# A change to a kernel

A Trainium2 kernel in Tile. Each change is traced through the code before it is run; then its result is given, and at the end why.

## The inputs

From the reference program:

~~~python
D_MODEL = 1024
BATCH = 1
SEQ = 1024
DEPTH = 1
D_MIX = D_MODEL
SB_HEAD_DIM = 64
SB_WIDTH = D_MIX // 2
SB_HEADS = SB_WIDTH // SB_HEAD_DIM
GDN_HEAD_DIM = 128
GDN_WIDTH = D_MIX - SB_WIDTH
GDN_HEADS = GDN_WIDTH // GDN_HEAD_DIM
CONV_WIDTH = 4
CHUNK = 64
BLOCK_Q = 128
EPS = 1e-6
IN_SPLITS = (SB_WIDTH, SB_WIDTH, SB_WIDTH, SB_WIDTH,
             GDN_WIDTH, GDN_WIDTH, GDN_WIDTH, GDN_WIDTH,
             GDN_HEADS, GDN_HEADS)
D_IN = sum(IN_SPLITS)
kernel_name = "hybrid_stickbreak_gated_deltanet_block"
_drawn_inputs = setup_inputs
def setup_inputs(seed: int = 0) -> dict:
    key = jax.random.key(seed)
    ks = jax.random.split(key, 10)
    f32 = jnp.float32
    x = jax.random.normal(ks[0], (BATCH, SEQ, D_MODEL), f32)
    norm1_w = 1.0 + 0.02 * jax.random.normal(ks[1], (DEPTH, D_MODEL), f32)
    w_in = jax.random.normal(ks[2], (DEPTH, D_MODEL, D_IN), f32) * D_MODEL ** -0.5
    sb_norm_w = 1.0 + 0.02 * jax.random.normal(ks[3], (DEPTH, SB_HEAD_DIM), f32)
    gdn_conv_w = jax.random.normal(ks[4], (DEPTH, CONV_WIDTH, 3 * GDN_WIDTH), f32) * CONV_WIDTH ** -0.5
    gdn_A_log = jnp.log(jax.random.uniform(ks[5], (DEPTH, GDN_HEADS), f32, 1.0, 16.0))
    dt = jnp.exp(jax.random.uniform(ks[6], (DEPTH, GDN_HEADS), f32, float(np.log(1e-3)), float(np.log(1e-1))))
    gdn_dt_bias = dt + jnp.log(-jnp.expm1(-dt))
    gdn_norm_w = 1.0 + 0.02 * jax.random.normal(ks[7], (DEPTH, GDN_HEAD_DIM), f32)
    w_out = jax.random.normal(ks[8], (DEPTH, D_MIX, D_MODEL), f32) * D_MIX ** -0.5
    final_norm_w = 1.0 + 0.02 * jax.random.normal(ks[9], (D_MODEL,), f32)
    return {"x": x, "norm1_w": norm1_w, "w_in": w_in, "sb_norm_w": sb_norm_w,
            "gdn_conv_w": gdn_conv_w, "gdn_A_log": gdn_A_log, "gdn_dt_bias": gdn_dt_bias,
            "gdn_norm_w": gdn_norm_w, "w_out": w_out, "final_norm_w": final_norm_w}
def setup_inputs(seed=0):
    import zlib
    import numpy as np
    out = dict(_drawn_inputs(seed))
    spreads = {}
    factors = {'norm1_w': 3.154, 'sb_norm_w': 6.45, 'gdn_norm_w': 7.69, 'final_norm_w': 2.846}
    for name, (base, spread) in spreads.items():
        noise = np.random.default_rng([zlib.crc32(name.encode()), seed]).standard_normal(out[name].shape)
        drawn = base * np.exp(spread * noise) if base else spread * noise
        out[name] = __import__('jax').numpy.asarray(drawn.astype(out[name].dtype))
    for name, factor in factors.items():
        out[name] = (out[name] * factor).astype(out[name].dtype)
    return out
~~~

## The kernel

This version passes the check below. Parts that the changes do not touch are left out, as marked.

~~~python
import heapq
from contextlib import ExitStack
import numpy as np
import concourse.bass as bass
import concourse.tile as tile
from concourse import mybir
from concourse.masks import make_identity
F32 = mybir.dt.float32
F32R = mybir.dt.float32r
I32 = mybir.dt.int32
AF = mybir.ActivationFunctionType
ALU = mybir.AluOpType
AX = mybir.AxisListType
P = 128
T = 1024
D = 1024
NB = T // P
NK = D // P
SBH = 8
SBD = 64
GH = 4
# ... lines 22 to 28 stand in the diff
def _rsqrt(V, pool, y, a, n, tag):
    u = pool.tile([P, n], F32, tag=tag, name=tag) if pool else tag
    V.tensor_scalar(y.bitcast(I32), a.bitcast(I32), -0.5, float(0x5F3759DF), ALU.mult, ALU.add)
    for _ in range(3):
        V.scalar_tensor_tensor(u, y, -0.5, y, ALU.mult, ALU.mult)
        V.tensor_tensor(u, u, a, ALU.mult)
        r = V.scalar_tensor_tensor(y, u, 1.5, y, ALU.add, ALU.mult)
    return r
def _rsqrt1(V, y, a, h, u):
    V.tensor_scalar(y.bitcast(I32), a.bitcast(I32), -0.5, float(0x5F3759DF), ALU.mult, ALU.add)
    V.tensor_scalar(h, a, -0.5, None, ALU.mult)
    for _ in range(3):
        V.scalar_tensor_tensor(u, y, h, y, ALU.mult, ALU.mult)
        V.scalar_tensor_tensor(y, u, 1.5, y, ALU.add, ALU.mult)
class Op:
    def __init__(self, eng, ins, cost, prio, seq, table):
        self.eng, self.ins, self.cost, self.prio, self.seq, self.table = eng, ins, cost, prio, seq, table
        self.waits, self.ready, self.end, self.users, self.followers, self.begun = 0, 0.0, None, [], [], False
        self.port, self.urgent = False, False
class Region:
    def __init__(self, shape, space, before):
        self.free = int(np.prod(shape[1:]))
        self.space = space
        n = 1 if space == bass.MemoryType.PSUM else 4 * self.free if space == "SB" else -(-self.free * shape[0] // 16)
        self.writer = np.full(n, -1, np.int64)
        self.mark = np.zeros(n, bool)
        self.reads, self.ops, self.before, self.prev, self.held = [], [], before, None, False
# ... lines 56 to 74 left out
    def __init__(self, ck, pool, space="SB", before=()):
        self.ck, self.pool, self.space, self.before = ck, pool, space, list(before)
        self.slots, self.all, self.last = {}, [], {}
# ... lines 78 to 83 left out
        slots = self.slots.setdefault(key, [])
        before = list(self.before)
# ... lines 86 to 91 left out
        self.last[key] = r
        slots.append(r)
        self.all.append(r)
        self.ck.regions[t.tensor.name] = r
        return t
    def room(self, tag, bufs):
        slots = self.slots.get(tag, ())
        return len(slots) < bufs or any(r.idle(self.ck.now) for r in slots)
    def ops(self):
        return [o for r in self.all for o in r.ops]
class Model:
    def __init__(self, engines):
        self.now, self.events, self.seq = 0.0, [], 0
        self.regions = {}
        self.heads = {e: [] for e in "VAGS"}
        self.busy = {e: False for e in "VAGS"}
        self.order = {e: [] for e in "VAGS"}
        self.pe, self.pe_busy, self.pe_began, self.table, self.dma = [], False, 0.0, None, 0.0
        self.prio, self.pe_rows = 0, 128
        self.held = {"V": 0.0, "G": 0.0}
        self.soon, self.eager, self.urgent = {e: {} for e in "VAGS"}, True, False
        for e, real in engines.items():
            setattr(self, e, Recorder(self, e, real))
# ... lines 115 to 117 left out
    def hold(self, held, *tiles):
        for t in tiles:
            self.regions[t.tensor.name].held = held
# ... lines 121 to 124 left out
    def record(self, eng, ins, outs, inputs, cost, table):
# ... lines 126 to 181 left out
        elif not op.waits:
# ... lines 183 to 196 left out
        u.ready = max(u.ready, t)
# ... lines 198 to 202 left out
    def finish(self, op):
        op.end = self.now
        for u in op.users:
            self.wake(u, op.end + self.hop(op, u))
        self.at(op.end + HOPS.get(op.eng + "P", 320), lambda: None)
# ... lines 208 to 212 left out
    def start(self, eng):
# ... lines 214 to 228 left out
        if op.port:
            wait = max(0.0, self.held["G" if eng == "V" else "V"] - self.now)
# ... lines 231 to 260 left out
    def __init__(self, model, eng, real):
        self.model, self.eng, self.real = model, eng, real
# ... lines 263 to 279 left out
    if eng == "V" and name in ("tensor_scalar", "tensor_copy") and outs[0].space != bass.MemoryType.PSUM and outs[0].shape[-1] % 2 == 0:
# ... lines 281 to 289 left out
def cost(eng, name, args, kw):
# ... lines 291 to 313 left out
        return 127 + 0.912 * n
    if name == "tensor_reduce":
        n = size(args[1])
# ... lines 317 to 322 stand in the diff
        self.waits, self.gate = [], None
    def ready(self, ck):
        if self.gate and not self.gate():
            return False
        return all(o.end is not None and o.end + HOPS.get(o.eng + "P", 320) <= ck.now for o in self.waits)
def interleave(ck, room, streams):
    while streams:
        now = []
        if not ck.pe:
            free = room()
# ... lines 333 to 340 left out
        ck.prio = s.other
# ... lines 342 to 354 left out
def block(tc, xT_d, x_d, n1_d, wE_d, wC_d, conv_d, alog_d, dtb_d, mixw_d, wo_d, fnw_d, out_d):
    nc = tc.nc
    ck = Model({"V": nc.vector, "A": nc.scalar, "G": nc.gpsimd, "P": nc.tensor, "S": nc.sync})
    V, A, G, TE, S = ck.V, ck.A, ck.G, ck.P, ck.S
    with ExitStack() as top:
        top.enter_context(tc.manual_schedule(engines={mybir.EngineType.PE}))
        def open_pool(name, space="SB", ctx=top, before=(), **kw):
            if space != "SB":
                kw["space"] = getattr(bass.MemoryType, space)
            return Pool(ck, ctx.enter_context(tc.tile_pool(name=name, bufs=1, **kw)), space, before)
        cst = open_pool("cst")
        dr = open_pool("dr", bass.MemoryType.DRAM)
        ps = open_pool("ps", bass.MemoryType.PSUM)
        def pst(tag, bufs):
            return ps.tile([P, 512], F32, tag=tag, bufs=bufs, name=tag)
        pp = lambda: pst("pp", 2)
        pc = lambda: pst("pc", 1)
        pz = lambda: pst("pz", 4)
        po = lambda: pst("po", 1)
        step = cst.tile([P, 512], F32, name="step")
        ident = step[:, 384:512]
        sel = cst.tile([P, P], F32, name="sel")
        conv = sel[:, 2:50].rearrange("p (a b) -> p a b", b=4)
        n1, mixw, rstd, rs8, ns8, al2 = [sel[:, 50 + 8 * i:58 + 8 * i] for i in range(6)]
        alog, dtb = al2[:, 0:GH], al2[:, GH:]
        rbc = cst.tile([P, T], F32, name="rbc")
# ... lines 381 to 385 left out
        rsg = cst.tile([P, GH, NB], F32, name="rsg")
# ... lines 387 to 392 left out
        v_s = dr.tile([NB, P, SBH, 2, SBD], F32R, name="v_s")
        gate_s = dr.tile([NK, P, T], F32, name="gate_s")
        o_s = dr.tile([4, P, T], F32, name="o_s")
        ss_s = dr.tile([4, 4, 2, 256], F32, name="ss_s")
        rs_s = dr.tile([4, 4, 2, 256], F32, name="rs_s")
        og_s = dr.tile([NB, P, GH, P], F32, name="og_s")
        cum_s = dr.tile([2, GH, NB, P], F32, name="cum_s")
        dt_s = dr.tile([GH, 2, P, 4, P], F32, name="dt_s")
        xd0 = dr.tile([32, 32], F32, name="xd0")
# ... lines 402 to 410 stand in the diff
        class Columns:
            def __init__(self, e):
                self.e, self.raw, self.hl = e, [], []
            def load(self):
                ck.prio, prio = WEIGHTS, ck.prio
                for u in range(2):
                    r = pr.tile([P, 512], F32, tag="wer", bufs=2, name="wer")
# ... lines 418 to 420 left out
            def split(self):
                ck.prio, prio = WEIGHTS, ck.prio
                r = self.raw[len(self.hl)]
                h = pr.tile([P, 4, P], F32R, tag="weh", bufs=3, name="weh")
                l = pr.tile([P, 4, P], F32R, tag="wel", bufs=3, name="wel")
                hf = h.rearrange("p k e -> p (k e)")
                A.activation(hf, r, AF.Copy)
                G.tensor_tensor(l.rearrange("p k e -> p (k e)"), r, hf.bitcast(F32), ALU.subtract)
                self.hl.append((h, l))
                ck.prio = prio
        def mm3(out, lh, ll, rh, rl, start, stop):
            TE.matmul(out, lh, rh, start=start, stop=False)
            TE.matmul(out, lh, rl, start=False, stop=False)
            TE.matmul(out, ll, rh, start=False, stop=stop)
        sm = at_.tile([P, 384], F32, tag="sg2", name="sm")
        ones, triu = [at_.tile([P, P * n], F32, tag=f"sg{n - 1}", name="one")[:, 0:P] for n in (1, 2)]
        ga = sm[:, 0:64].rearrange("p (b e) -> p b e", e=8)
# ... lines 438 to 441 left out
        G.affine_select(triu, ones, pattern=[[1, P]], compare_op=ALU.is_ge, fill=0.0, base=0, channel_multiplier=-1)
        def sums(tags):
            n = 3 - len(tags)
            t = [at_.tile([P, n, 512], F32R, tag=tag, bufs=bufs, name="xt") for tag, bufs in tags]
            return t[0][:, 0, :], t[-1][:, n - 1, :]
        rows = [("kh", 1), ("kl", 1), ("q2", 1), ("v2a", 2), ("v2a", 2), ("cc", 2), ("cc", 2), ("sg7", 1)]
        xt = {"2": [sums(t) for t in [[("ah", 2), ("al", 2)], [("ah", 2), ("al", 2)], [("sg6", 1), ("sg5", 1)], [("sg4", 1), ("sg3", 1)]]]}
        lower, upper = slice(0, 512), slice(512, T)
# ... lines 450 to 456 left out
            w = (pr if last else s0).tile([P, 264], F32, **(dict(tag="wel", bufs=3) if last else dict(tag="w", bufs=7)), name="w")
# ... lines 458 to 462 left out
        raw, cols0 = {}, {}
        korder = (0, 4, 1, 5, 2, 6, 3, 7)
        for k in korder:
# ... lines 466 to 473 left out
            if k > 3:
                A.activation(r[:, upper], r[:, upper], AF.Copy, scale=n1k)
                A.activation(xh[:, k, lower], r[:, lower], AF.Copy, scale=n1k)
# ... lines 477 to 483 stand in the diff
                bs = slice(b * P, (b + 1) * P)
                mm3(qp[b][:, 0:264], xh[:, k, bs], xl[:, k, bs], cols0[k][:, 0, :], cols0[k][:, 1, :], k == 0, k == 7)
        S.dma_start(alog, alog_d.partition_broadcast(P))
        S.dma_start(dtb, dtb_d.partition_broadcast(P))
        for b in range(6, NB):
            bs = slice(b * P, (b + 1) * P)
            for k in korder:
                mm3(qp[b][:, 0:264], xh[:, k, bs], xl[:, k, bs], cols0[k][:, 0, :], cols0[k][:, 1, :], k == 0, k == 7)
        for b in range(NB):
            tag, bufs = rows[b]
            xr = at_.tile([P, T], F32, tag=tag, bufs=bufs, name="xr")
# ... lines 495 to 500 left out
        ck.prio = RSTD
        V.tensor_scalar(ssx, ssx, 1.0 / D, EPS, ALU.mult, ALU.add)
        _rsqrt(V, None, rstd, ssx, NB, ux)
        ck.prio = 0
# ... lines 505 to 539 left out
            dg = at_.tile([P, 2, P], F32, tag="oe", bufs=2, name="dg")
# ... lines 541 to 551 left out
                pt = pr.tile([P, 264], F32, tag="weh", bufs=3, name="vr")
# ... lines 553 to 555 left out
        ck.eager = False
# ... lines 557 to 573 left out
        gd = open_pool("gd", ctx=gdn_ctx, before=s0.ops())
        gi, xinv = [], []
        def inverse_tiles():
            s1_ctx.close()
            gi.append(open_pool("gi", ctx=gdn_ctx, before=s1.ops(), side="right"))
# ... lines 579 to 583 left out
        flags = {"v0": True}
        gst = {}
# ... lines 586 to 623 left out
            cs = at_.tile([P, 2 * P], F32, tag="oe", bufs=2, name="cs")
# ... lines 625 to 644 left out
                lo = pr.tile([P, 512], F32R, tag="kt", bufs=2, name="kt")
                kt = lo.bitcast(F32)
                first(V.tensor_tensor, kt, pt, rbc[:, hs], ALU.mult)
                hi = pr.tile([P, 512], F32R, tag="sqh", bufs=1, name="sqh")
# ... lines 649 to 653 left out
        def q_evac(i):
            def evac(pt, half):
                hs = slice(half * 512, (half + 1) * 512)
                hi = pr.tile([P, 512], F32R, tag="sqh", bufs=1, name="sqh")
                lo = pr.tile([P, 512], F32R, tag="kt", bufs=2, name="kt")
                first(A.activation, hi, pt, AF.Copy)
                first(V.tensor_tensor, lo, pt, hi.bitcast(F32), ALU.subtract)
                S.dma_start(qk_s[i, 0, :, hs].bitcast(F32), hi.bitcast(F32))
                return S.dma_start(qk_s[i, 1, :, hs].bitcast(F32), lo.bitcast(F32))
            return evac
        gate7 = []
        def z_evac(i):
# ... lines 666 to 671 stand in the diff
                A.activation(zs, zt, AF.Sigmoid)
                r = G.tensor_tensor(zt, zt, zs, ALU.mult)
                if i == NK - 1:
                    gate7.append(zt)
                    return r
                return S.dma_start(gate_s[n, :, hs], zt)
# ... lines 678 to 714 left out
            def __init__(self, names):
                self.names = names
                self.evacs, self.hl, self.a, self.s = [], [], [], None
# ... lines 718 to 733 left out
            def sums(self):
                if self.s is None:
                    ck.prio, prio = BANK, ck.prio
                    a11, a12, a21, a22 = self.a
                    s1, s2 = self.s = [gd.tile([P, 512], F32, tag="at", bufs=2, turn=True, name="ws") for _ in range(2)]
                    ck.hold(True, s1, s2)
                    V.tensor_tensor(s1, a21, a22, ALU.add)
                    V.tensor_tensor(s2, a11, s1, ALU.subtract)
                    V.tensor_tensor(a21, a21, a11, ALU.subtract)
                    self.src = [a11, s2, a12, a21, a22, s1, s2]
                    ck.prio = prio
# ... lines 745 to 751 left out
                h = pr.tile([P, 4, P], F32R, tag="weh", bufs=3, name="weh")
                l = pr.tile([P, 4, P], F32R, tag="wel", bufs=3, name="wel")
# ... lines 754 to 787 left out
            def split(nxt, n):
                while nxt and len(nxt[1].hl) < n:
                    nxt[1].split()
# ... lines 791 to 898 left out
        def until(name):
            yield lambda: name in flags
            yield flags[name]
# ... lines 902 to 1010 left out
            at = gd.tile([P, 4, P], F32, tag="at", bufs=2, turn=True, name="at")
# ... lines 1012 to 1040 left out
            br = gi[0].tile([P, 32, 32], F32, tag="br", name="br")
# ... lines 1042 to 1061 left out
            wc = gi[0].tile([P, 8, 32], F32, tag="wc", name="wc")
# ... lines 1063 to 1115 left out
        def gdn_chain(h, g):
# ... lines 1117 to 1122 left out
            for j in range(4):
# ... lines 1124 to 1140 left out
                if c < NB - 1:
# ... lines 1142 to 1146 left out
                    else:
                        t_s = V.scalar_tensor_tensor(s_new, s_prev, gsc["egl"][:, h, c:c + 1], ds, ALU.mult, ALU.add)
                    yield None if pend else t_s
                if pend:
                    yield pend.pop()()
                def out(c=c, j=j, s_in=s_prev, vr=vr):
                    ob = pz()[:, 0:P]
# ... lines 1154 to 1160 stand in the diff
                    return t_s
                pend.append(out)
                if c < NB - 1:
# ... lines 1164 to 1166 left out
            gst[h]["state"] = s_prev
        hd = {}
        ccs = []
        def attention():
            yield lambda: "dec" in flags and "sums" in flags
            for i in range(2):
                ccs.append(at_.tile([P, T + 1], F32, tag="cc", bufs=2, name="cc"))
# ... lines 1174 to 1176 left out
                kh = at_.tile([P, T], F32R, tag="kh", name="kh")
                kl = at_.tile([P, T], F32R, tag="kl", name="kl")
                q2 = at_.tile([P, T], F32R, tag="q2", name="q2")
                v2 = at_.tile([P, NB, P], F32R, tag="v2a", bufs=2, name="v2a")
# ... lines 1181 to 1241 left out
                    ah = at_.tile([P, 512], F32R, tag="ah", bufs=2, name="ah")
                    al = at_.tile([P, 512], F32R, tag="al", bufs=2, name="al")
# ... lines 1244 to 1258 left out
                    oe = at_.tile([P, 2 * P], F32, tag="oe", bufs=2, turn=True, name="oe")
# ... lines 1260 to 1285 left out
        def factors():
            for heads, sums, quarters in ((slice(0, 3), "23", range(4)), (3, "32", range(3)), (3, "33", range(3, 4))):
# ... lines 1288 to 1290 left out
                pieces = lambda d: (d[heads, quarters[0]:quarters[-1] + 1].rearrange("p h t -> (p h t)") if heads == 3
                                    else d[heads].rearrange("j p h t -> (j p h t)")).rearrange("(q f) -> q f", f=m)
                yield S.dma_start(ss, pieces(ss_s))
                ck.urgent = True
                _rsqrt(V, None, rs, ss, m, us)
                ck.urgent = False
                r = S.dma_start(pieces(rs_s), rs)
                for j in range(3) if sums == "23" else [3]:
# ... lines 1299 to 1463 stand in the diff
                tc.add_manual_dep(b.ins, a.ins.name, order, reason="order")
def kernel(x, norm1_w, w_in, sb_norm_w, gdn_conv_w, gdn_A_log, gdn_dt_bias, gdn_norm_w, w_out, final_norm_w):
    import numpy as np
    import concourse.bacc as bacc
    from concourse.bass_utils import run_bass_kernel_spmd
    arrays = layout(x, norm1_w, w_in, sb_norm_w, gdn_conv_w, gdn_A_log, gdn_dt_bias, gdn_norm_w, w_out, final_norm_w)
    nc = bacc.Bacc("TRN2", target_bir_lowering=False, num_devices=1, dynamic_dma_scratch_size=1024)
    args = [nc.dram_tensor(n, a.shape, mybir.dt.from_np(a.dtype), kind="ExternalInput").ap() for n, a in arrays.items()]
    args.append(nc.dram_tensor("out", (T, D), F32, kind="ExternalOutput").ap())
# ... lines 1473 to 1486 left out
    mixw = np.stack([np.concatenate([sbw, sbw])] * 4 + [np.asarray(gdn_norm_w)[0]] * 4, axis=1)
# ... lines 1488 to 1490 left out
~~~

## The check

Each version is built for the chip and then run in the instruction-level simulator with its race detector on. The run must end, and the outputs must be finite and agree with the reference within bounds. A version can fail by a data race, a semaphore race, a deadlock, NaN or inf, wrong values, a read of memory that it has not written, or a refusal by the build. The simulator fills memory that was never written with NaN and refuses most reads of bytes that still belong to an earlier tile. Tile gives a tile its slot at its first write; tiles of one tag take their slots in the order in which the code first writes them, while other ready work may be reordered; a deadlock over slots is found when the kernel is built.

## Change 1, to the kernel above

~~~diff
--- before.py
+++ after.py
@@ -22,7 +22,7 @@
 EPS = 1e-6
 ORDER = "a0+a1 G01+G00 a2+a3 k0+k1 G02 G1 k2 G2 k3 G3 z0 z1 z2 z3 z4 z5 z6 z7".split()
 WINDOWS = 6
-OUT_WEIGHTS, DELTA, WEIGHTS, COMBINED, LATE, BANK, SPLIT, RSTD, WINDOW, OUTPUT, RESULT, DECAYS = -1, 0, 2, 3, 0.5, 5, 4, -0.5, 10, 12, 20, 25
+OUT_WEIGHTS, DELTA, WEIGHTS, COMBINED, LATE, BANK, SPLIT, RSTD, WINDOW, OUTPUT, RESULT, DECAYS, SUMS, SCALES, PIECES = -1, 0, 2, 3, 0.5, 5, 4, -0.5, 10, 12, 20, 25, 22, 21, 11
 HOPS = {"AV": 124, "AG": 145, "AA": 130, "VV": 124, "VA": 150, "VG": 200, "GV": 118, "GA": 150, "GG": 125, "PA": 156, "PV": 127,
         "PG": 156, "AP": 320, "VP": 320, "GP": 320, "SP": 970, "PS": 156}
 PORT = 60
@@ -317,6 +317,13 @@
     if name == "tensor_tensor_scan":
         return 60 + 2.09 * n
     return (130 if name in ("scalar_tensor_tensor", "tensor_scalar") and isinstance(args[2], bass.AP) else 69) + 1.04 * n
+class Halves:
+    def __init__(self, tiles):
+        self.tiles = tiles
+    def __getitem__(self, at):
+        p, k, cols = at
+        n = cols.start // 512
+        return self.tiles[n][p, k, cols.start - 512 * n:cols.stop - 512 * n]
 class Stream:
     def __init__(self, gen, prio, other):
         self.gen, self.prio, self.other = gen, prio, other
@@ -402,9 +409,10 @@
         at_ = open_pool("att", side="right")
         proj_ctx = top.enter_context(ExitStack())
         pr = open_pool("pr", side="right")
-        px = open_pool("px", ctx=proj_ctx, side="right")
-        xh = px.tile([P, NK, T], F32R, name="xh")
-        xl = px.tile([P, NK, T], F32R, name="xl")
+        pxu = open_pool("pxu", ctx=proj_ctx, side="right")
+        low_ctx = top.enter_context(ExitStack())
+        pxl = open_pool("pxl", ctx=low_ctx, side="right")
+        xh, xl = [Halves([p.tile([P, NK, 512], F32R, name=f"x{n}") for p in (pxl, pxu)]) for n in "hl"]
         s0_ctx, s1_ctx = [top.enter_context(ExitStack()) for _ in range(2)]
         s0 = open_pool("s0", ctx=s0_ctx)
         s1 = open_pool("s1", ctx=s1_ctx, side="right")
@@ -477,7 +485,7 @@
                 A.activation(xh[:, k, upper], r[:, upper], AF.Copy)
                 V.scalar_tensor_tensor(xl[:, k, lower], r[:, lower], n1k, xh[:, k, lower].bitcast(F32), ALU.mult, ALU.subtract)
                 V.tensor_tensor(xl[:, k, upper], r[:, upper], xh[:, k, upper].bitcast(F32), ALU.subtract)
-            for hs in () if k > 3 else (slice(0, T),) if k else (slice(0, 256), slice(256, 512), upper):
+            for hs in () if k > 3 else (lower, upper) if k else (slice(0, 256), slice(256, 512), upper):
                 A.activation(xh[:, k, hs], r[:, hs], AF.Copy, scale=n1k)
                 V.scalar_tensor_tensor(xl[:, k, hs], r[:, hs], n1k, xh[:, k, hs].bitcast(F32), ALU.mult, ALU.subtract)
             for b in range(6):
@@ -666,6 +674,8 @@
             n = (i + 4) % NK
             def evac(pt, half):
                 hs = slice(half * 512, (half + 1) * 512)
+                if i == NK - 1:
+                    ck.prio = LATE - 0.1
                 zt = pr.tile([P, 512], F32, tag="kt", bufs=2, name="zt")
                 first(V.tensor_tensor, zt, pt, rbc[:, hs], ALU.mult)
                 zs = pr.tile([P, 512], F32, tag="sqh", bufs=1, name="zs")
@@ -1154,7 +1164,12 @@
                     if c > 0:
                         TE.matmul(ob, kq[:, j, 1, :], s_in, start=True, stop=False)
                     TE.matmul(ob, at[:, j, :], vr, start=(c == 0), stop=True)
-                    oe = gi[0].tile([P, P], F32, tag="goe", name="goe")
+                    if h < GH - 1:
+                        oe = gi[0].tile([P, P], F32, tag="goe", name="goe")
+                    else:
+                        if c == 0:
+                            gst["oe"] = gi[0].tile([P, NB, P], F32, tag="br", name="goe")
+                        oe = gst["oe"][:, c, :]
                     A.activation(oe, ob, AF.Copy)
                     S.dma_start(og_s[c, :, h, :], oe)
                     A.activation(ob, ob, AF.Square, accum_out=ssg[:, h, c:c + 1])
@@ -1299,165 +1314,358 @@
                     for p in quarters:
                         flags[f"c{j}{2 * p}."] = flags[f"c{j}{2 * p + 1}."] = r
                 yield
-        wts = {}
+        ready, done, slots, xres, xraw = {}, set(), [], {}, {}
+        wmat, wready = {}, {}
+        f32 = lambda ap: ap.bitcast(F32)
         pools = {}
-        def wo_raw(k):
-            pool, tag, bufs = {4: (pools[0], "wor", 1), 5: (pools[0], "xr", 1), 6: (pools[0], "mh", 1), 7: (pools[0], "ml", 1),
-                               0: (at_, "v2a", 2), 1: (at_, "kh", 1), 2: (at_, "sg7", 1), 3: (at_, "v2a", 2)}[k]
-            r = pool.tile([P, D], F32, tag=tag, bufs=bufs, name="wor")
-            wts[k] = r
-            return S.dma_start(r, wo_d[k * P:(k + 1) * P, :])
-        def wo_split(k):
-            w, pool = wts[k], pools[k < 4]
-            wh, wl = [pool.tile([P, D], F32R, name=f"wo{n}{k}") for n in "hl"]
-            A.activation(wh, w, AF.Copy, scale=mixw[:, k:k + 1])
-            wts[k] = (wh, wl, V.scalar_tensor_tensor(wl, w, mixw[:, k:k + 1], wh.bitcast(F32), ALU.mult, ALU.subtract))
+        last_window, last_pair = f"s{SBH - 1}{NB - 1}", f"e{SBH - 1}{NB // 2 - 1}"
+        two = lambda ap: ap.rearrange("p (c n) -> p c n", c=2)
+        def quadrant(name, hi, lo, part=None):
+            for k in range(4) if part is None else part:
+                wmat[name, k] = (hi[:, k, :], lo[:, k, :])
         def out_weights():
             yield lambda: "g" in flags
             gdn_ctx.close()
-            pools[0] = open_pool("f0", before=gd.ops() + gi[0].ops())
-            flags["pool0"] = True
-            raws = [wo_raw(k) for k in range(4, NK)]
-            for k in range(4, NK):
-                yield raws[k - 4]
-                wo_split(k)
+            f0 = pools[0] = open_pool("f0", before=gd.ops() + gi[0].ops())
+            raws, todo = [], []
+            LOWS = {"T1": V, "T2": V, "T3": V, "T4": V}
+            wdh, wdl = [f0.tile([P, 4, D], F32R, name=f"wd{n}") for n in "hl"]
+            def row(k, pool=f0, tag="raw", bufs=6):
+                w = pool.tile([P, D], F32, tag=tag, bufs=bufs, name="wor")
+                ck.hold(True, w)
+                ck.prio = OUT_WEIGHTS
+                S.dma_start(w, wo_d[k * P:(k + 1) * P, :])
+                ck.prio = SCALES
+                r = A.activation(w, w, AF.Copy, scale=mixw[:, k:k + 1])
+                ck.prio = OUT_WEIGHTS
+                return w, r
+            def half(w):
+                return w[:, lower], w[:, upper]
+            def split_row(w, h, l, prio):
+                ck.prio = prio
+                A.activation(h, w, AF.Copy)
+                return V.tensor_tensor(l, w, h.bitcast(F32), ALU.subtract)
+            for k in range(4):
+                w = f0.tile([P, D], F32, tag="raw", bufs=6, turn=True, name="wor")
+                raws.append((w, S.dma_start(w, wo_d[(4 + k) * P:(5 + k) * P, :])))
+            for k, (w, r) in enumerate(raws):
+                yield r
+                sc = mixw[:, 4 + k:5 + k]
+                A.activation(wdh[:, k], w, AF.Copy, scale=sc)
+                wready["11", k] = wready["12", k] = V.scalar_tensor_tensor(wdl[:, k], w, sc, f32(wdh)[:, k], ALU.mult, ALU.subtract)
             flags["wo"] = True
-            yield lambda: f"s{SBH - 1}{NB - 1}" in flags
-            for k in (0, 1):
-                wo_raw(k)
+            for n, hs in ((1, lower), (2, upper)):
+                quadrant(f"1{n}", wdh[:, :, hs], wdl[:, :, hs])
+            wa = [row(k)[0] for k in (2, 3, 0, 1)]
+            yield lambda: last_window in flags
+            def pieces(k, tags):
+                h, l = [at_.tile([P, D], F32R, tag=tag, bufs=bufs, name="wa") for tag, bufs in tags]
+                w = wa[(2, 3, 0, 1).index(k)]
+                ck.prio = PIECES
+                A.activation(h, w, AF.Copy)
+                r = V.tensor_tensor(l, w, f32(h), ALU.subtract)
+                for n, hs in ((1, lower), (2, upper)):
+                    wmat[f"2{n}", k], wready[f"2{n}", k] = (h[:, hs], l[:, hs]), r
+                if k > 1:
+                    ck.hold(False, w)
+            def sums(w, u):
+                ck.prio = SUMS
+                (b11, b12), (b21, b22) = half(w), half(u)
+                for d, a, b, op in ((b11, b12, b11, ALU.subtract), (b12, b12, b22, ALU.subtract), (b22, b11, b22, ALU.subtract), (b21, b21, b22, ALU.add)):
+                    V.tensor_tensor(d, a, b, op)
+                return {"T2": b22, "T1": b11, "T3": b12, "T4": b21}
+            pieces(2, (("kh", 1), ("kl", 1)))
+            pieces(3, (("cc", 2), ("cc", 2)))
+            yield lambda: last_pair in flags
+            pieces(0, (("q2", 1), ("sg7", 1)))
+            pieces(1, (("v2a", 2), ("v2a", 2)))
+            for tags in (((at_, "ah", 2), (at_, "al", 2)),) * 2 + (((at_, "sg3", 1), (at_, "sg4", 1)), ((at_, "sg5", 1), (at_, "sg6", 1))):
+                slots.append([pool.tile([P, 512], F32R, tag=tag, bufs=bufs, name="mo") for pool, tag, bufs in tags])
             flags["late"] = True
-            yield lambda: f"e{SBH - 1}{NB // 2 - 1}" in flags
-            for k in (2, 3):
-                wo_raw(k)
+            wd = []
+            for k in range(2):
+                yield lambda: f0.room("raw", 6)
+                wd.append((row(4 + k)[0], wa[2 + k]))
+                t = sums(*wd[k])
+                todo.append((k, t))
+            flags["w0"] = True
+            def split_sums(k, t, *names):
+                ck.prio = SUMS
+                for name in names:
+                    h, l = wmat[name, k]
+                    A.activation(h, t[name], AF.Copy)
+                    wready[name, k] = LOWS[name].tensor_tensor(l, t[name], f32(h), ALU.subtract)
+            yield lambda: "z7.0" in flags
+            low_ctx.close()
+            f1 = open_pool("f1", before=pxl.ops())
+            for n in (2, 1):
+                quadrant(f"T{n}", *[f1.tile([P, 4, 512], F32R, name=f"wt{n}{m}") for m in "hl"])
+            for name in ("T2", "T1"):
+                for k in range(2):
+                    split_sums(*todo[k], name)
             yield lambda: "proj" in flags
             proj_ctx.close()
-            pools[1] = open_pool("f1", before=px.ops(), side="right")
-            for k in range(4):
-                ck.prio = LATE if k else OUT_WEIGHTS
-                wo_split(k)
-            fnw = wts["fnw"] = pools[1].tile([P, D], F32, name="fnw")
-            S.dma_start(fnw, fnw_d.partition_broadcast(P))
-            flags["fnw"] = True
-        ready = {}
+            f2 = open_pool("f2", before=pxu.ops(), side="right")
+            for n in (3, 4):
+                quadrant(f"T{n}", *[f2.tile([P, 4, 512], F32R, name=f"wt{n}{m}") for m in "hl"])
+            ck.prio = OUT_WEIGHTS
+            for tags in ((("weh", 3), ("wel", 3)),) * 3:
+                slots.append([pr.tile([P, 512], F32R, tag=tag, bufs=bufs, name="mp") for tag, bufs in tags])
+            xres["junk"], xres["fnw"] = pr.tile([P, 512], F32, tag="wer", bufs=2, name="junk"), two(rbc)
+            S.dma_start(rbc, fnw_d.partition_broadcast(P))
+            flags["end"] = True
+            for k in range(2):
+                split_sums(*todo[k], "T3", "T4")
+                ck.hold(False, *wd[k])
+            for k in range(2, 4):
+                pair = []
+                for n in (4 + k, k):
+                    yield lambda: f0.room("raw", 6)
+                    pair.append(row(n))
+                wd.append([p[0] for p in pair])
+                yield [p[1] for p in pair]
+                t = sums(*wd[k])
+                split_sums(k, t, "T2", "T1", "T3", "T4")
+                ck.hold(False, *wd[k])
+            flags["ts"] = True
+        def use(b, g):
+            if b < 2:
+                return 2 * (1 - g) + b
+            return 2 * b + 1 - g
+        def free(i):
+            return i % 7 < len(slots) and (i < 7 or i - 7 in done)
+        def slot(i):
+            return slots[i % 7]
+        def residual():
+            for b in range(NB):
+                yield lambda: ("w0" if b < 2 else "ts") in flags and "t33" in flags and pools[0].room("raw", 6)
+                x = pools[0].tile([P, D], F32, tag="raw", bufs=6, name="xr")
+                ck.hold(True, x)
+                S.dma_start(x, x_d[b * P:(b + 1) * P, :])
+                ready["x", b] = two(x)
+                xraw[b] = x
         def mixed_delta():
             for b in range(NB):
-                yield lambda: "wo" in flags and "rsg" in flags and "z3" in flags and (b < 2 or "late" in flags and f"e{SBH - 1}{NB // 2 - 1}" in flags) and (b < 3 or "fnw" in flags and f"m{b - 3}" in flags)
-                fi = pools[0]
-                mx = fi.tile([P, 512], F32, **(dict(tag="wor") if b % 3 == 2 else dict(tag="mx", bufs=2, turn=True)), name="mx")
-                gt = (at_.tile([P, 4, P], F32, tag="sg4", name="gt") if b % 3 == 2 else fi.tile([P, 4, P], F32, tag="gt", bufs=2, turn=True, name="gt"))
+                yield lambda: "wo" in flags and "rsg" in flags and "z3" in flags and pools[0].room("gt", 2) and (b < 2 or "t33" in flags) and (b < 2 or f"m{b - 2}" in flags)
+                mx = pools[0].tile([P, 512], F32, tag="mx", bufs=2, turn=True, name="mx")
+                gt = pools[0].tile([P, 512], F32, tag="gt", bufs=2, name="gt")
+                ck.hold(True, gt)
                 S.dma_start(mx, og_s[b].rearrange("p h d -> p (h d)"))
-                S.dma_start(gt, gate_s[4:8, :, b * P:(b + 1) * P].rearrange("k e t -> e k t"))
+                S.dma_start(gt.rearrange("p (k t) -> p k t", k=4), gate_s[4:8, :, b * P:(b + 1) * P].rearrange("k e t -> e k t"))
                 for g in range(GH):
                     gs = slice(g * P, (g + 1) * P)
                     r = A.activation(mx[:, gs], mx[:, gs], AF.Copy, scale=rsg[:, g, b:b + 1])
                 ready["mx", b] = (mx, gt)
-                flags[f"mx{b}1"] = r
+                flags[f"mx{b}"] = r
+        def load_attention():
+            for b in range(NB):
+                bs = slice(b * P, (b + 1) * P)
+                yield lambda: all(f"c{j}{b}." in flags for j in range(4)) and "wo" in flags and pools[0].room("oa", 2) and (b < 2 or f"l{b - 2}" in flags)
+                rb = pools[0].tile([P, 4, P], F32, tag="rb", bufs=2, turn=True, name="rb")
+                oa = pools[0].tile([P, 512], F32, tag="oa", bufs=2, name="oa")
+                ck.hold(True, oa)
+                for u in range(2):
+                    S.dma_start(rb[64 * u:64 * u + 64], rs_s[:, b // 2, u, (b % 2) * P:(b % 2) * P + P].unsqueeze(0).to_broadcast([SBD, 4, P]))
+                S.dma_start(oa.rearrange("p (j t) -> p j t", j=4), o_s[:, :, bs].rearrange("j r t -> r j t"))
+                ready["lo", b] = (oa, rb)
         def mixed_attention():
             for b in range(NB):
                 bs = slice(b * P, (b + 1) * P)
-                yield lambda: all(f"c{j}{b}." in flags for j in range(4)) and "z6" in flags and (b < 2 or f"l{b - 2}" in flags)
-                oa, rb, ga = [pools[0].tile([P, n, P], F32, tag=t, bufs=2, turn=True, name=t) for t, n in (("oa", 4), ("rb", 4), ("ga", 3))]
-                S.dma_start(oa, o_s[:, :, bs].rearrange("j r t -> r j t"))
-                for u in range(2):
-                    S.dma_start(rb[64 * u:64 * u + 64], rs_s[:, b // 2, u, (b % 2) * P:(b % 2) * P + P].unsqueeze(0).to_broadcast([SBD, 4, P]))
-                S.dma_start(ga, gate_s[0:3, :, bs].rearrange("k e t -> e k t"))
-                G.tensor_tensor(rb[:, 0:3, :], rb[:, 0:3, :], ga, ALU.mult)
+                yield lambda: ("lo", b) in ready and ("z7" if b % 2 else "z6") in flags
+                oa, rb = ready["lo", b]
+                for k0, n, tag in ((0, 2, "sg1"), (2, 1, "sg0")) if b % 2 else ((0, 3, "sg2"),):
+                    ga = at_.tile([P, n, P], F32, tag=tag, name="ga")
+                    S.dma_start(ga, gate_s[k0:k0 + n, :, bs].rearrange("k e t -> e k t"))
+                    G.tensor_tensor(rb[:, k0:k0 + n, :], rb[:, k0:k0 + n, :], ga, ALU.mult)
                 yield lambda: ("z7" if b >= 4 else "z7.0") in flags
                 ready["oa", b] = (oa, rb)
-                flags[f"oa{b}0"] = G.tensor_tensor(rb[:, 3, :], rb[:, 3, :], gate7[b // 4][:, (b % 4) * P:(b % 4) * P + P], ALU.mult)
-        def halves():
-            return [(0, 1), (1, 1), (0, 0), (1, 0)] + [(b, g) for b in range(2, NB) for g in (1, 0)]
+                flags[f"oa{b}"] = G.tensor_tensor(rb[:, 3, :], rb[:, 3, :], gate7[b // 4][:, (b % 4) * P:(b % 4) * P + P], ALU.mult)
+        def split(i, src, eng):
+            h, l = slot(i)
+            A.activation(h, src, AF.Copy)
+            ready[i] = eng.tensor_tensor(l, src, f32(h), ALU.subtract)
+        def plain():
+            return [(0, 1), (1, 1), (0, 0), (1, 0), (2, 1), (2, 0), (3, 1), (3, 0)]
         def prepare():
-            for b, g in halves():
-                bs = slice(b * P, (b + 1) * P)
+            def delta(b, out=None):
+                yield from until(f"mx{b}")
+                mx, gt = ready["mx", b]
+                yield lambda: ps.room("pz", 4)
+                tp = pz()
+                ck.hold(out is None, tp)
+                for j in range(4):
+                    TE.transpose(tp[:, j * P:(j + 1) * P], mx[:, j * P:(j + 1) * P], ident)
+                flags[f"m{b}"] = True
+                V.tensor_tensor(tp if out is None else out, tp, gt, ALU.mult)
+                return tp
+            def heads(b):
+                yield from until(f"oa{b}")
+                oa, rb = ready["oa", b]
+                V.tensor_tensor(oa, oa, rb.rearrange("p j t -> p (j t)"), ALU.mult)
+                flags[f"l{b}"] = True
+                return oa
+            for b, g in plain():
+                src = yield from (delta if g else heads)(b)
+                yield lambda: free(use(b, g))
+                split(use(b, g), src, V)
+                ck.hold(False, src)
                 if g:
-                    yield from until(f"mx{b}1")
-                    mx, gt = ready["mx", b]
-                    yield lambda: b == 0 or "late" in flags and (b < 2 or f"f{b - 2}" in flags)
-                    pool = (pools[0], at_)[b % 2]
-                    xr = pool.tile([P, D], F32, **(dict(tag="cc", bufs=2) if b % 2 else dict(tag="xr")), name="xr")
-                    S.dma_start(xr, x_d[bs, :])
-                    mh = pool.tile([P, NK, P], F32R, tag=("mh", "kl")[b % 2], name="mh")
-                    ml = pool.tile([P, NK, P], F32R, tag=("ml", "q2")[b % 2], name="ml")
-                    ready[b] = (mh, ml, xr)
-                    tp = pz()
-                    for j in range(4):
-                        TE.transpose(tp[:, j * P:(j + 1) * P], mx[:, j * P:(j + 1) * P], ident)
-                else:
-                    yield from until(f"oa{b}0")
-                    oa, rb = ready["oa", b]
-                mh, ml, xr = ready[b]
-                hv, lv = [t[:, 4 * g:4 * g + 4, :].rearrange("p k t -> p (k t)") for t in (mh, ml)]
-                fv = pools[0].tile([P, 512], F32, tag="mf", bufs=2, name="mf")
-                if g:
-                    V.tensor_tensor(fv, tp, gt.rearrange("p k t -> p (k t)"), ALU.mult)
-                    flags[f"m{b}"] = True
-                else:
-                    V.tensor_tensor(fv, oa.rearrange("p j t -> p (j t)"), rb.rearrange("p j t -> p (j t)"), ALU.mult)
-                    flags[f"l{b}"] = True
-                A.activation(hv, fv, AF.Copy)
-                ready[b, g] = G.tensor_tensor(lv, fv, hv.bitcast(F32), ALU.subtract)
+                    ck.hold(False, ready["mx", b][1])
+                yield
+            for p in range(2, 4):
+                u = 8 + 7 * (p - 2)
+                yield lambda: free(u)
+                a11 = yield from delta(2 * p)
+                ck.hold(False, ready["mx", 2 * p][1])
+                split(u, a11, V)
+                a12 = yield from heads(2 * p)
+                yield from until(f"mx{2 * p + 1}")
+                s3 = a21 = ready["mx", 2 * p + 1][1]
+                yield from delta(2 * p + 1, a21)
+                a22 = yield from heads(2 * p + 1)
+                def into(i, src, eng):
+                    yield lambda: free(i)
+                    split(i, src, eng)
+                su = pr.tile([P, 512], F32, tag="sqh", name="su")
+                ck.hold(True, su)
+                G.tensor_tensor(su, a21, a22, ALU.add)
+                V.tensor_tensor(s3, a21, a11, ALU.subtract)
+                if p == 2:
+                    yield from into(u + 1, a12, V)
+                yield from into(u + 4, su, V)
+                V.tensor_tensor(su, a11, su, ALU.subtract)
+                ck.hold(False, a11)
+                yield from into(u + 5, su, V)
+                G.tensor_tensor(su, a12, su, ALU.add)
+                for i, src in ((2, s3), (3, a22), (6, su)) if p == 2 else ((3, a22), (2, s3), (1, a12), (6, su)):
+                    yield from into(u + i, src, V)
+                ck.hold(False, su, a12, a22, s3)
                 yield
         def product():
-            ys = {}
-            for b, half in halves():
-                if b > 1 and half:
+            def term(pt, i, name, cols=slice(0, 512), start=True, stop=True):
+                yield lambda: i in ready and (name, 3) in wready
+                yield ready[i]
+                h, l = slot(i)
+                for k in range(4):
+                    yield wready[name, k]
+                    wh, wl = wmat[name, k]
+                    ks = slice(k * P, (k + 1) * P)
+                    mm3(pt, h[:, ks], l[:, ks], wh[:, cols], wl[:, cols], start and k == 0, stop and k == 3)
+            def finish(b, y, sy, last=False):
+                for n in range(2):
+                    A.activation(xres["junk"], y[:, n], AF.Square, scale=D ** -0.5, accum_out=sy[:, n:n + 1])
+                V.scalar_tensor_tensor(sy[:, 0:1], sy[:, 0:1], EPS, sy[:, 1:2], ALU.add, ALU.add)
+                ck.hold(False, xraw[b])
+                ry = pools[0].tile([P, 1], F32, tag="ry", bufs=2, name="ry")
+                _rsqrt1(V, ry, sy[:, 0:1], sy[:, 1:2], sy[:, 2:3])
+                if last:
+                    ck.prio, prio = LATE, ck.prio
+                    for n in range(2):
+                        (G, V)[n].tensor_tensor(y[:, n], y[:, n], xres["fnw"][:, n], ALU.mult)
+                        A.activation(y[:, n], y[:, n], AF.Copy, scale=ry[:, 0:1])
+                    ck.prio = prio
+                else:
+                    V.scalar_tensor_tensor(y, y, ry[:, 0:1], xres["fnw"], ALU.mult, ALU.mult)
+                S.dma_start(out_d[b * P:(b + 1) * P, :].rearrange("p (c n) -> p c n", c=2), y)
+                flags[f"f{b}"] = True
+            sums = lambda: pools[0].tile([P, 3], F32, tag="sy", bufs=2, name="sy")
+            bank, ys = {}, {}
+            for b, g in plain():
+                if b > 1 and g:
                     continue
-                yield lambda: (b, half) in ready
-                yield ready[b, half]
-                mh, ml, xr = ready[b]
-                last = b == NB - 1
-                parts = [slice(0, 512), slice(512, 768), slice(768, D)] if last else [slice(0, 512), slice(512, D)]
-                ks = [4, 5, 6, 7, 0, 1, 2, 3]
-                if b < 2:
-                    ks = ks[0:4] if half else ks[4:8]
-                if not half:
-                    yield lambda: "fnw" in flags
-                    y = pools[1].tile([P, D], F32, tag="y", bufs=2, name="y")
-                    sy = pools[1].tile([P, 3], F32, tag="sy", bufs=2, name="sy")
-                for n, k in [(n, k) for n in range(len(parts)) for k in ks]:
-                    if k < 4 and b == 0:
-                        yield wts[k][2]
-                    hs = parts[n]
-                    w = hs.stop - hs.start
-                    if k == 4:
-                        tag, bufs = ("pp", 2) if b > 1 else ("pz", 4) if b else (("po", "pc")[n], 1)
-                        yield lambda: ps.room(tag, bufs) and (b or f"e{SBH - 1}{NB // 2 - 1}" in flags)
-                        ys[b, n] = pst(tag, bufs)[:, 0:w]
-                    pt = ys[b, n]
-                    mm3(pt, mh[:, k, :], ml[:, k, :], wts[k][0][:, hs], wts[k][1][:, hs], k == 4, k == 3)
-                    if k == 3:
-                        V.tensor_tensor(y[:, hs], pt, xr[:, hs], ALU.add)
-                        if last:
-                            A.activation(xr[:, hs], y[:, hs], AF.Square, scale=D ** -0.5, accum_out=sy[:, n:n + 1])
-                            G.tensor_tensor(y[:, hs], y[:, hs], wts["fnw"][:, hs], ALU.mult)
-                            if n == 1:
+                for n in range(2):
+                    if g or b > 1:
+                        tag, bufs = ("pz", 4) if b == 1 else ("pp", 2) if b else (("po", "pc")[n], 1)
+                        yield lambda: ps.room(tag, bufs) and last_pair in flags
+                        bank[b, n] = pst(tag, bufs)
+                        ck.hold(True, bank[b, n])
+                    if b > 1:
+                        yield from term(bank[b, n], use(b, 1), f"1{n + 1}", stop=False)
+                        if n:
+                            done.add(use(b, 1))
+                    yield from term(bank[b, n], use(b, g), f"{2 - g}{n + 1}", start=bool(g), stop=not g)
+                    if not g:
+                        if not n:
+                            yield lambda: ("x", b) in ready
+                            ys[b] = ready["x", b]
+                        V.tensor_tensor(ys[b][:, n, :], bank[b, n], ys[b][:, n, :], ALU.add)
+                        ck.hold(False, bank[b, n])
+                    yield
+                done.add(use(b, g))
+                if not g:
+                    finish(b, ys[b], sums())
+            for p in range(2, 4):
+                last = p == 3
+                u, a, b = 8 + 7 * (p - 2), 2 * p, 2 * p + 1
+                plan = {"A": (0, "11"), "B": (1, "21"), "C": (5, "T2"), "D": (4, "T1"), "E": (2, "T3"), "F": (3, "T4"), "G": (6, "22")}
+                yield lambda: ("x", a) in ready and ("x", b) in ready
+                ya, yb = ready["x", a], ready["x", b]
+                add = lambda y, pt, eng=V: eng.tensor_tensor(y, pt, y, ALU.add)
+                for q in "ADCFEBG" if last else "ABCDEFG":
+                    i, wname = plan[q]
+                    tag, bufs = {"A": (("pc", "po")[p % 2], 1), "D": ("pz", 4), "G": ("pz", 4)}.get(q, ("pp", 2))
+                    yield lambda: ps.room(tag, bufs)
+                    pt = pst(tag, bufs)
+                    ck.hold(True, pt)
+                    if q == "G" and last:
+                        y, sy = ready["x", a], syl
+                        for n in range(2):
+                            cs = slice(256 * n, 256 * n + 256)
+                            yield from term(pt[:, cs], u + i, wname, cs)
+                            V.tensor_tensor(y[:, 1, cs], pt[:, cs], y[:, 1, cs], ALU.add)
+                            A.activation(xres["junk"][:, cs], y[:, 1, cs], AF.Square, scale=D ** -0.5, accum_out=sy[:, 1 + n:2 + n])
+                            G.tensor_tensor(y[:, 1, cs], y[:, 1, cs], xres["fnw"][:, 1, cs], ALU.mult)
+                            if not n:
                                 V.scalar_tensor_tensor(sy[:, 0:1], sy[:, 0:1], EPS, sy[:, 1:2], ALU.add, ALU.add)
+                            yield
+                        break
+                    yield from term(pt, u + i, wname)
+                    done.add(u + i)
+                    if q == "A":
+                        w = pr.tile([P, 512], F32, tag="wer", bufs=2, name="wc")
+                        add(ya[:, 0], pt)
+                        A.activation(w, pt, AF.Copy)
+                    elif q == "B":
+                        add(ya[:, 0], pt)
+                    elif q == "C":
+                        add(w, pt)
+                        add(ya[:, 1], w, G)
+                    elif q == "D":
+                        add(yb[:, 1], pt)
+                        add(ya[:, 1], pt)
+                    elif q == "E":
+                        add(w, pt)
+                        add(yb[:, 0], w, G)
+                        add(yb[:, 1], w, V if last else G)
+                    elif q == "F":
+                        add(yb[:, 0], pt)
+                    else:
+                        add(ya[:, 1], pt)
+                    ck.hold(False, pt)
+                    if q == ("E" if last else "F"):
+                        finish(b, ready["x", b], sums(), last)
+                    if last and q == "B":
+                        y, syl = ready["x", a], sums()
+                        A.activation(xres["junk"], y[:, 0], AF.Square, scale=D ** -0.5, accum_out=syl[:, 0:1])
+                        G.tensor_tensor(y[:, 0], y[:, 0], xres["fnw"][:, 0], ALU.mult)
                     yield
-                if half:
-                    continue
-                ry = pools[1].tile([P, 1], F32, tag="ry", bufs=2, name="ry")
-                os_ = slice(b * P, (b + 1) * P)
-                if last:
+                if not last:
+                    finish(a, ready["x", a], sums())
+                else:
+                    os_ = slice(a * P, (a + 1) * P)
+                    ry = pools[0].tile([P, 1], F32, tag="ry", bufs=2, name="ry")
                     V.tensor_tensor(sy[:, 0:1], sy[:, 0:1], sy[:, 2:3], ALU.add)
                     _rsqrt1(V, ry, sy[:, 0:1], sy[:, 1:2], sy[:, 2:3])
-                    A.activation(y[:, 0:512], y[:, 0:512], AF.Copy, scale=ry[:, 0:1])
-                    S.dma_start(out_d[os_, 0:512], y[:, 0:512])
-                    V.tensor_scalar(y[:, 512:D], y[:, 512:D], ry[:, 0:1], None, ALU.mult)
-                    S.dma_start(out_d[os_, 512:D], y[:, 512:D])
-                else:
-                    A.activation(xr, y, AF.Square, scale=D ** -0.5, accum_out=sy[:, 0:1])
-                    V.tensor_scalar(sy[:, 0:1], sy[:, 0:1], EPS, None, ALU.add)
-                    _rsqrt1(V, ry, sy[:, 0:1], sy[:, 1:2], sy[:, 2:3])
-                    V.scalar_tensor_tensor(y, y, ry[:, 0:1], wts["fnw"], ALU.mult, ALU.mult)
-                    S.dma_start(out_d[os_, :], y)
-                flags[f"f{b}"] = True
+                    A.activation(y[:, 0], y[:, 0], AF.Copy, scale=ry[:, 0:1])
+                    S.dma_start(out_d[os_, 0:512], y[:, 0])
+                    V.tensor_scalar(y[:, 1], y[:, 1], ry[:, 0:1], None, ALU.mult)
+                    S.dma_start(out_d[os_, 512:D], y[:, 1])
         fill = Stream(projections(), 100, RESULT)
         pre = Stream(delta_pre(), 0.7, DELTA + 0.7)
         interleave(ck, lambda: ps.room("pz", 4),
                    [Stream(delta_scan(), 0, DELTA), Stream(delta_solve(), 0.5, DELTA + 0.5), Stream(delta_blocks(), 0.6, DELTA + 0.6),
                     pre, Stream(delta_late(), 0.65, DELTA + 0.65), Stream(attention(), 9.995, WINDOW), Stream(out_weights(), -3, OUT_WEIGHTS), fill,
-                    Stream(mixed_delta(), -2, OUTPUT), Stream(mixed_attention(), -1.5, OUTPUT), Stream(factors(), -1, 4), Stream(prepare(), 50, DELTA), Stream(product(), 101, DELTA)])
+                    Stream(mixed_delta(), -2, OUTPUT), Stream(residual(), -1.2, OUTPUT + 1), Stream(load_attention(), -1.6, OUTPUT), Stream(mixed_attention(), -1.5, OUTPUT), Stream(factors(), -1, 4), Stream(prepare(), 50, DELTA), Stream(product(), 101, DELTA)])
         order = mybir.DependencyInfo(mybir.DependencyClass.NoSync, mybir.DependencyReason.DATA)
         for ops in ck.order.values():
             for a, b in zip(ops, ops[1:]):
~~~

### Trace

1. Hunks in order.
 - Constants: adds the priorities SUMS, SCALES and PIECES.
 - `Halves`: a Python view over two tiles.
 - Pools: `px` becomes `pxu` and `pxl`, each two [P,8,512] tiles, 32 KiB per partition.
 - k loop: `slice(0, T)` becomes `(lower, upper)`.
 - z evacuation: a priority for i = 7.
 - GDN output: head 3 uses a [P,8,128] tile on tag `br`.
 - Tail: rewritten as plain products for blocks 0 to 3 and seven-product pairs (4,5) and (6,7). It touches, among others, tags raw, mx, gt, rb, oa, sg0 to sg7, ah, al, weh, wel, wer, sqh and all PSUM tags.

2. `Halves`. With cols = 640:768, n = 1 and the slice is 128:256 of tile 1. With 256:512, n = 0. A slice across 512 would break, which is why `slice(0, T)` was cut. The printed uses (`bs`, `lower`, `upper`, the 256 pieces) stay in one half; uses in left-out lines cannot be checked.

3. Pool order. The right side stacks att, pr, pxu, pxl, then s1 or gi. `gdn_ctx.close()` precedes `low_ctx.close()`, which waits for "z7.0", and `proj_ctx.close()` follows "proj". That is last in, first out. Lower x is last needed by half 0 of z7, the last name in ORDER. f1 and f2 need 4 × 8 KiB each, equal to what pxl and pxu free.

4. Space of f0. New: wd 32, raw 24, mx, gt, rb and oa 4 each, total 72 KiB plus small sy and ry. Old: wor, xr, mh, ml 16, wo 32, mx 4, gt 4, oa 4, rb 4, ga 3, mf 4, total 71 KiB. Growth is about 1 KiB.

5. `gst["oe"]` on `br`: 8·128 floats = 4 KiB, the size of `br` [P,32,32]. Could a later `br` tile take the slot between c = 0 and c = 7? 32 blocks of 32 rows match 8 chunks × 4 diagonal blocks, which suggests one inversion per head. Head 3 is the last, so no later `br` would follow. The solve loop is left out, so this stays an inference.

6. Algebra. `sums`: b11 = B12−B11 = T1; b12 = B12−B22 = −T3; b22 = T1−B22 = −T2; b21 = B21−T2 = −T4. The left operands: su = A21+A22 = S1; s3 = A21−A11 = −S3; su = A11−S1 = −S2; su = A12−S2 = S4. So C = (−S2)(−T2) = P6, D = P5, E = P7, F = −P4, G = S4·B22. Output a gets A+B on the left and w(P1+P6)+D+G on the right; b gets w+E+F on the left and w+E+D on the right. These are the Winograd sums. `wa[2 + k]` holds rows 0 and 1, matching row(4+k).

7. The reordered last pair "ADCFEBG": after E, b has D, F, E and both w additions, so `finish(b, ...)` is complete. After B, ya[:,0] has A and B, so its square is right. `syl` columns 0, 1 and 2 are combined with EPS before `_rsqrt1`.

8. Operand slots, index mod 7. The plain products use 0 to 7: use(0,1)=0, use(1,1)=1, use(0,0)=2, use(1,0)=3, then 4 to 7. Index 7 needs 0 done. Pair 2 uses 8 to 14; index 8 needs 1 and 14 needs 7, all plain. Pair 3 fills 15, 19, 20, 18, 17, 16, 21, needing 8, 12, 13, 11, 10, 9, 14, all finished by pair 2. No cycle.

9. Tag raw, six slots. Four unheld rows come first, then wa holds 4; `pieces` for 2 and 3 free two; rows 4 and 5 make 4 held. x0 and x1 make 6. After "end" the four T rows are released, and rows 6, 2, 7, 3 fit beside x0 and x1. Residual b ≥ 2 waits for "ts". gt and oa hold two each per pair and are released at its end, so blocks 6 and 7 load afterwards.

10. PSUM. A held pz for a11, two held pz for block 1 and a transpose bank fit in 4. The last G writes columns 0:256, V reads them, then PE starts 256:512 in the same bank. Do they collide? The Trainium skill says two engines on one bank and quadrant collide, and that a `first_mm` matmul clears only bits. Both use the one tile `pt`, whose same-bank accesses Tile serialises, and the first half is already complete.

11. Engine rules. GpSimd operands are su, a21 (gt), a12 and a22 (oa), w, y, rb, ga, gate7 and fnw: all SBUF. V instructions with PSUM have one PSUM tensor input, for example `V.tensor_tensor(s3, a21, a11, ...)`. The Trainium skill forbids GpSimd in PSUM and a second PSUM input; neither occurs.

12. `ga` on sg0, sg1, sg2: 128, 256, 384 floats, equal to the sizes used at the start. They may be loaded before the last window; the "lo" gate needs all four c flags, which for blocks 0 to 5 come after quarters 0 to 2 of head pair 3. The attention's use of sg0 to sg2 is left out.

13. "end" is set but nobody waits for it. Could `finish(0)` read `xres["junk"]` too early? heads(0) needs "z7.0" and its gate; product has priority number 101 behind the projections at 100, with two 24-matmul terms still to issue. "proj" is then expected first, though by scheduling and not by a gate.

14. `junk` on wer is not held, and `w` is allocated twice from the same two slots. The choice among idle slots is in left-out lines. At p = 2 the other slot has been idle longer; at p = 3 the old `w` was last touched before `junk`'s final squares. A least-recent choice is safe; the printed lines do not settle it.

15. rbc is overwritten by fnw after "proj", when its printed readers, the evacuations, have been recorded; Tile orders the DMA behind them. `yield [p[1] for p in pair]` fits `self.waits`, which is a list.

16. Weighing: no certain fault was found. The riskiest new accesses are the reused wer slot and the ungated `junk`; the latter rests on stream priority. The slot arithmetic and algebra close, by `free(i)` and the `ck.hold` calls. The forecast is a pass, with a build deadlock over slots as the main alternative.

Verdict before the run: it passes the check (chance of passing: 70 in 100).

### Result

The version passed the check. It also gave the right result on a Trainium2 chip.

## Why change 1 passed

A near version deadlocked:

~~~text
DeadlockException: Deadlock detected!
Tile oa_7540 (needed by I-7543, InstDMACopy from kernel.py::266) is waiting for a slot of tag 'oa' (without tag= or offset=, a tile's tag is its name) of pool 'f0' (bufs=2); all of that tag's slots are held by oa_7365, oa_7443.
Tile mp_7246 (needed by I-7463, InstTensorTensor from kernel.py::266) is waiting for a slot of tag 'kt' of pool 'pr' (bufs=2); all of that tag's slots are held by mp_7245, zt_7219.
Tile pp_7625 (needed by I-7626, InstMatmult from kernel.py::266) is waiting for a slot of tag 'pp' (without tag= or offset=, a tile's tag is its name) of pool 'ps' (bufs=2); all of that tag's slots are held by pp_7519, pp_7566.
[cut]
~~~

From that version to this one:

~~~diff
--- before.py
+++ after.py
@@ -1410,5 +1410,5 @@
                 quadrant(f"T{n}", *[f2.tile([P, 4, 512], F32R, name=f"wt{n}{m}") for m in "hl"])
             ck.prio = OUT_WEIGHTS
-            for tags in ((("weh", 3), ("wel", 3)),) * 3 + ((("kt", 2), ("kt", 2)),):
+            for tags in ((("weh", 3), ("wel", 3)),) * 3:
                 slots.append([pr.tile([P, 512], F32R, tag=tag, bufs=bufs, name="mp") for tag, bufs in tags])
             xres["junk"], xres["fnw"] = pr.tile([P, 512], F32, tag="wer", bufs=2, name="junk"), two(rbc)
@@ -1434,7 +1434,7 @@
             return 2 * b + 1 - g
         def free(i):
-            return i % 8 < len(slots) and (i < 8 or i - 8 in done)
+            return i % 7 < len(slots) and (i < 7 or i - 7 in done)
         def slot(i):
-            return slots[i % 8]
+            return slots[i % 7]
         def residual():
             for b in range(NB):
~~~

The delicate place is the pool of operand pairs in `slots`. It holds four pairs on `ah`/`al` and `sg3` to `sg6`, plus `((("weh", 3), ("wel", 3)),) * 3`, so 4 + 3 = 7, matching `i % 7` in `free` and `slot`. None sits on tag `kt`. That matters because `zt = pr.tile([P, 512], F32, tag="kt", bufs=2, name="zt")` for z7 stays in `gate7`, and `gate7[b // 4]` is read up to block 7.

The near version added `(("kt", 2), ("kt", 2))` as an eighth pair, with modulus 8. Its message shows `mp_7246` waiting for `kt`, held by `mp_7245` and `zt_7219`. `zt_7219` is likely `gate7[1]`, released only after the gate multiplies of blocks 4 to 7. Each of those blocks first needs an `oa` tile, and `oa_7540` waits on two held slots. They likely belong to blocks 3 and 4, whose release stands at or behind the stalled I-7463, likely the low split of index 7 (`use(3, 0)`). So the pair waited for the gate, the gate for `oa`, and `oa` for the pair. The wait for `pp` likely follows from it.

The deciding rule comes from the message: a tile waits until a slot of its tag is released. With seven pairs, nothing written by `split` needs a `kt` slot.

The trace in hindsight. The forecast was right. Step 8 came nearest: its index recurrences hold, but it weighed only `done` and never the tags behind the slots, so the long-lived `gate7` tiles on `kt` went untested. Step 9, "gt and oa hold two each per pair and are released at its end", is false for the even block's gt: `ck.hold(False, ready["mx", 2 * p][1])` follows directly after the first `delta`. Step 13, "two 24-matmul terms", is false: one term is 4 × 3 = 12 matmuls, 24 for both. Step 5 (inversion order), step 12 (attention's use of sg0 to sg2) and step 14 (slot choice) rested on left-out lines. The pass settles these and the ungated `junk` for this build.

To carry over. When a change parks rotating operand pairs on tags used earlier, list each tile still live on those tags and check that its last reader does not wait, through any other tag, on the instruction that first writes the new pair.
